# A change to a kernel

A Trainium2 kernel in raw Bass. Each change is traced through the code before it is run; then its result is given, and at the end why.

## The inputs

From the reference program:

~~~python
D_MODEL = 1024
BATCH = 1
SEQ = 256
DEPTH = 2
DEC_BATCH = 8
DEC_SEQ = 4
PAST_LEN = 2048
PAGE_SIZE = 128
N_A_LAYERS = DEPTH // 2
N_B_LAYERS = DEPTH - N_A_LAYERS
N_DENSE = (DEPTH + 1) // 2
N_MOE = DEPTH // 2
CONV_WIDTH = 31
N_HEADS = 16
HEAD_DIM = 64
N_KV_HEADS = 4
GROUP = N_HEADS // N_KV_HEADS
BLOCK = 64
TOP_N = 16
WINDOW = 512
CMP_HIDDEN = 2 * HEAD_DIM
FORCE_SCORE = 1e4
Q_BLOCK = 32
N_BUCKETS = 32
MAX_EXACT = N_BUCKETS // 2
MAX_DISTANCE = 128
D_FF = 2816
N_EXPERTS = 8
TOP_K_EXPERTS = 2
D_FF_EXPERT = 2816
KV_SLOTS = 6
PAGED_SLOTS = 4
EPS = 1e-6
NEG = -1e30
TINY = 1e-30
kernel_name = "yoco_conformer_conv_nsa_decoder_step"
~~~

The reference program's inputs, by name, type and shape:

~~~text
x_prompt: float32 [1, 256, 1024]
x_sample: float32 [8, 4, 1024]
cache_kv: float32 [160, 128, 4, 4, 64]
state_win_kv: float32 [8, 512, 2, 4, 64]
state_conv: float32 [1, 8, 30, 1024]
page_table: int32 [8, 16]
norm_mix: float32 [2, 1024]
norm_ffn: float32 [2, 1024]
norm_kv: float32 [1024]
norm_final: float32 [1024]
conv_w_pw1: float32 [1, 1024, 2048]
conv_b_pw1: float32 [1, 2048]
conv_w_dw: float32 [1, 31, 1024]
conv_b_dw: float32 [1, 1024]
conv_ln_g: float32 [1, 1024]
conv_ln_b: float32 [1, 1024]
conv_w_pw2: float32 [1, 1024, 1024]
conv_b_pw2: float32 [1, 1024]
w_kv: float32 [1024, 1536]
cmp_pos: float32 [2, 64, 64]
cmp_w1: float32 [2, 4096, 128]
cmp_w2: float32 [2, 128, 64]
nsa_w_in: float32 [1, 1024, 1072]
nsa_w_out: float32 [1, 1024, 1024]
rel_bias: float32 [32, 16]
ffn_w_gate: float32 [1, 1024, 2816]
ffn_w_up: float32 [1, 1024, 2816]
ffn_w_down: float32 [1, 2816, 1024]
moe_w_router: float32 [1, 1024, 8]
moe_w_gate: float32 [1, 8, 1024, 2816]
moe_w_up: float32 [1, 8, 1024, 2816]
moe_w_down: float32 [1, 8, 2816, 1024]
~~~

## The kernel

This version passes the check below. Parts that the changes do not touch are left out, as marked.

~~~python
import math
from contextlib import ExitStack
import numpy as np
import concourse.bass as bass
from concourse import mybir
F32 = mybir.dt.float32
I32 = mybir.dt.int32
ALU = mybir.AluOpType
ACT = mybir.ActivationFunctionType
AXX = mybir.AxisListType.X
P = 128
D = 1024
# ... lines 13 to 19 left out
NH, HD, NKV, G = 16, 64, 4, 4
KVC = NKV * HD
# ... lines 22 to 24 left out
NFREE = NBLK - 2
NBK = 32
DFF, FC = 2816, 22
NE = 8
GC = 3 * NH
EPS, NEG, TINY, FORCE = 1e-6, -1e30, 1e-30, 1e4
PAIRS = NB // 2
RING = 5
# ... lines 33 to 40 stand in the diff
    nf = np.maximum(n, 1).astype(np.float32)
    large = 16 + (np.log(nf / 16) / math.log(128 / 16) * 16).astype(np.int32)
    return np.where(n < 16, n, np.minimum(large, NBK - 1))
def constants():
    c = {}
    c["ident"] = np.eye(P)
    c["flip"] = np.eye(P)[::-1]
    y = np.arange(TOE)
    oh = np.zeros((NBK + 1, TOE))
# ... lines 50 to 53 left out
    q = np.arange(TP)
    ohc = np.zeros((NBK, 2, 4, P))
    mc = np.zeros((P, 2, 4))
    for qt in range(2):
        for n in range(4):
            d = q[qt * P:(qt + 1) * P] - (n * BLOCK + BLOCK - 1)
            ohc[bucket(d), qt, n, np.arange(P)] = 1
# ... lines 61 to 63 left out
    r = np.arange(P)
    rb, rh, rt = r // 64, (r // 4) % 16, r % 4
    def onehot(pos):
        m = np.zeros((4, NBK, len(pos)))
        for t in range(4):
            m[t, bucket(PAST + t - pos), np.arange(len(pos))] += 1
            m[t, NBK - 1] -= 1
        return m.reshape(P, -1)
    c["oh_smp"] = np.concatenate([onehot(np.arange(PAST - WIN, PAST)),
                                  onehot(PAST + np.arange(TSN) % TS),
                                  onehot(np.arange(NBLK) * BLOCK + BLOCK - 1)], 1)
    c["last_bucket"] = (np.arange(P) % NBK == NBK - 1).astype(float)[:, None]
    c["own_token"] = (np.arange(P)[:, None] // NBK == np.arange(4)[None]).astype(float)
    kb, kt = np.arange(TSN) // TS, np.arange(TSN) % TS
    mn = np.zeros((P, PAIRS, TSN))
    sel = np.zeros((TSN, PAIRS, P))
    for pr in range(PAIRS):
        mn[:, pr] = np.where((kb[None] == 2 * pr + rb[:, None]) & (kt[None] <= rt[:, None]), 0, NEG)
# ... lines 82 to 84 left out
    c["mask_win"] = np.where(np.arange(4)[None] >= rt[:, None], 0, NEG)
    c["row_head"] = (rh[:, None] == np.arange(16)[None]).astype(float)
    c["row_half"] = (rh[:, None] // 4 % 2 == np.arange(2)[None]).astype(float)
    c["same_kv"] = ((r[:, None] // 16 == r[None] // 16) & (rt[:, None] == rt[None])).astype(float)
    i = np.arange(NFREE)
    c["earlier"] = np.broadcast_to((i[None] < i[:, None]).reshape(1, -1), (P, NFREE * NFREE))
# ... lines 91 to 96 stand in the diff
def build(nc, a, out):
    ctx = ExitStack()
    with ctx:
        sem_names = {}
        def sem(name):
            if name not in sem_names:
                sem_names[name] = ctx.enter_context(nc.semaphore(name))
            return sem_names[name]
        base0 = ctx.enter_context(nc.sbuf_tensor("arena", [P, ARENA // 4], F32))
        cursor = [0]
        def view(off, *shape, parts=P):
            n = int(np.prod(shape))
# ... lines 109 to 115 left out
        def take(*shape, parts=P):
            off = cursor[0]
            cursor[0] += int(np.prod(shape))
            return view(off, *shape, parts=parts)
# ... lines 120 to 194 left out
        edge = take(NFREE)
# ... lines 196 to 200 left out
        biasc = take(2, 4, NH)
        wr = take(KD, NE)
        before = take(P)
# ... lines 204 to 209 stand in the diff
        ohtoe = take(TOE, parts=NBK + 1)
        rel33 = take(NH, parts=NBK + 1)
        ohcp = take(8, P, parts=NBK)
# ... lines 213 to 278 left out
        Ye = take(D)
# ... lines 280 to 297 left out
        rkB = take(3, NE, NE)
        HT = He.rearrange("p a b -> p (a b)")
        key8 = take(NE)
        rank8 = take(NE)
        place = take(2, NE)
        cap8 = take(NE)
        room8 = take(NE)
        sort8 = take(NE, NE)
# ... lines 306 to 314 left out
        Hs = sqflat[:, 0:8 * P].rearrange("p (a c) -> p a c", a=2)
        es = sqflat[:, 8 * P:16 * P].rearrange("p (a c) -> p a c", a=2)
# ... lines 317 to 322 left out
        zero = view(top_l0, D)
# ... lines 324 to 326 left out
        ps = ctx.enter_context(nc.psum_tensor("ps", [P, 8, 512], F32))
        xg_dram = nc.dram_tensor("xg_scratch", [(3 * NE + 2) * P, D], F32, kind="Internal").ap()
        yg_dram = nc.dram_tensor("yg_scratch", [3 * NE * P, D], F32, kind="Internal").ap()
# ... lines 330 to 334 left out
        def cols(w, c0, slot, n=256):
# ... lines 336 to 340 left out
        for j in range(4):
            for half in range(2):
                plan.append(lambda s, c=half * D + j * 256: cols(a["conv_w_pw1"][0], c, s))
        for u in range(11):
            for w in ("ffn_w_gate", "ffn_w_up"):
                plan.append(lambda s, w=w, c=u * 256: cols(a[w][0], c, s))
        for k in range(11):
            plan.append(rows2(a["ffn_w_down"][0], k))
        for j in range(6):
            plan.append(lambda s, c=j * 256: cols(a["w_kv"], c, s))
        def win_slot(s, pr, gg):
            w = a["nsa_w_in"][0]
            v = s.rearrange("p (k g q d) -> p k g q d", k=KD, g=2, q=2)
            return [(v[:, :, g2, q, :], w[:, c0:c0 + HD].rearrange("(k p) n -> p k n", p=P))
                    for q in range(2) for g2 in range(2)
                    for c0 in [512 * pr + 256 * q + HD * (2 * gg + g2)]]
        for pr in range(2):
            for gg in range(2):
                plan.append(lambda s, pr=pr, gg=gg: win_slot(s, pr, gg))
        def wout_slot(s, c0):
            w = a["nsa_w_out"][0][:, c0:c0 + 256].rearrange("(p q g d) n -> p q d g n", p=2, q=2, g=4)
            v = s.rearrange("x (p g n) -> x p g n", p=2, g=4)
            return [(v[64 * q:64 * q + 64, pr], w[pr, q]) for pr in range(2) for q in range(2)]
        for j in range(4):
            plan.append(lambda s, c=j * 256: wout_slot(s, c))
        NPRE = len(plan)
        full = [sem(f"ring_full{s}") for s in range(RING)]
        counts, need = [0] * RING, []
        for g, f in enumerate(plan):
            s = g % RING
            counts[s] += 16 * len(f(ring[:, s, :]))
            need.append((s, counts[s]))
        mfull = [(full[s], counts[s]) for s in range(RING)] + [(sem(f"kv_in{u}"), (PAIRS - 1) * (64 if u < 8 else 32))
                                                              for u in range(0, 10, 2)] + [(sem("kv_first0"), 4 * 64 + 32)]
        M0 = -(-NPRE // RING) * RING
# ... lines 376 to 383 stand in the diff
            def __call__(self, ins):
                self.n += 1
# ... lines 386 to 405 left out
        def kv_unit(eng, page, pr, u):
# ... lines 407 to 412 left out
            elif pr == 1 and u < 5:
                eng.wait_ge(sem("prompt_done"), 1)
            elif pr == 1:
# ... lines 416 to 432 left out
        def _(sp):
            def weights(g0, g1):
                for g in range(g0, g1):
                    if g >= RING:
                        sp.wait_ge(slot_used, g - RING + 1)
# ... lines 438 to 443 left out
            sp.dma_start(pagesI, a["page_table"].rearrange("b n -> (b n)").unsqueeze(0)).then_inc(sem("pt_in"), 16)
# ... lines 445 to 453 left out
            sp.wait_ge(slot_used, 8)
# ... lines 455 to 469 left out
            sp.wait_ge(sem("y_put"), YZERO)
# ... lines 471 to 479 left out
            def expert_slot(e, turn, k):
                slot = mslots[k % MRING]
                if k < 22:
                    w = a["moe_w_up" if k % 2 else "moe_w_gate"][0]
                    c0 = (k // 2) * 256
# ... lines 485 to 491 left out
            def expert_slots(e, turn, k0=0):
                for k in range(k0, 33):
                    last = k - MRING
                    sp.wait_ge(slot_used, turn * EPAD + (M0 + (4 * (last // 4) + 4 if 0 <= last < 20 else last + 1)))
                    expert_slot(e, turn, k)
            def experts(j, turn):
                e = sp.value_load(orderI[0:1, bass.ds(j, 1)], min_val=0, max_val=NE - 1)
                expert_slots(bass.ds(e, 1), turn)
            sp.wait_ge(sem("o_ready"), PAIRS)
            for k in range(MRING):
                if k < RING:
                    sp.wait_ge(slot_used, M0 + k - RING + 1)
# ... lines 504 to 520 left out
        def _(gp):
# ... lines 522 to 552 left out
            nc.gpsimd.memset(zero, 0.0).then_inc(sem("zero_made"), 1)
            gp.wait_ge(sem("zero_made"), 1)
            for b in range(3 * NE + 2):
                gp.dma_start(xg_dram[b * P:(b + 1) * P, :], zero).then_inc(sem("xg_zero"), 16)
            gp.wait_ge(sem("xg_zero"), 26 * 16)
            gp.wait_ge(sem("y_put"), YZERO)
# ... lines 559 to 579 left out
        def _(act):
# ... lines 581 to 613 left out
            for u in range(4):
                act.wait_ge(slot_used, START["pw1"] + 2 * u + 2)
# ... lines 616 to 622 left out
            def hidden_out(b):
                act.wait_ge(sem("cmp_used"), b + 1)
                bk = 2 * (b % 2)
                sc.activation(hid, ps[:, bk:bk + 2, 0:P], ACT.Copy).then_inc(sem("hid_ev"), 1)
# ... lines 627 to 633 left out
            def blocks_out(b):
                act.wait_ge(sem("co_mm"), b + 1)
                sc.activation(kcT[:, :, b, :], ps[:, 5, 0:2 * NBLK].rearrange("p (a b) -> p a b", a=2), ACT.Copy)
                sc.activation(vc[:, b, :], ps[0:NBLK, 5, 256:256 + KVC], ACT.Copy).then_inc(sem("co_ev"), 1)
# ... lines 638 to 640 left out
            for j in range(4):
                q = slice(32 * j, 32 * j + 1)
                ins = sc.activation(pz[q], ps[q, 6:8, 0:P], ACT.Copy)
            ins.then_inc(sem("pz_ready"), 1)
            act.wait_ge(sem("pb_mm"), 1)
            sc.activation(pbias, ps[:, 5, 254:256], ACT.Copy).then_inc(sem("pb_ready"), 1)
# ... lines 647 to 649 left out
            for b in range(1, NB - 1):
                hidden_out(b)
                if b == NB - 2:
                    act.wait_ge(sem("ln_sum"), 1)
                    sc.activation(rstd, ps[:, 6, 0:T], ACT.Copy, scale=1.0 / D).then_inc(sem("ln_mean"), 1)
# ... lines 655 to 659 left out
            for c in range(KD):
                if c % (KD // 2) == 0:
                    act.wait_ge(sem("ln_hat"), 1 + c // (KD // 2))
                sc.activation(xnT[:, c, :], acc[:, c, :], ACT.Silu, scale=vec[:, LNG + c:LNG + c + 1],
# ... lines 664 to 667 left out
                   .then_inc(sem("w1p_in"), 16)
                act.dma_start(w2[:, kvi, :], a["cmp_w2"][kvi]).then_inc(sem("w1p_in"), 16)
            act.wait_ge(sem("pw2_mm"), 4)
# ... lines 671 to 677 stand in the diff
                act.dma_start(dst, a[name].rearrange("p (a b) -> p a b", a=dst.shape[1])).then_inc(sem("in_att"), 16)
            for t in range(4):
                act.dma_start(rel4[32 * t:32 * t + 32, :], a["rel_bias"]).then_inc(sem("in_att"), 16)
            act.dma_start(wgate, a["nsa_w_in"][0][:, D:D + GC].rearrange("(k p) n -> p k n", p=P))\
               .then_inc(sem("in_att"), 16)
            act.dma_start(wr, a["moe_w_router"][0].rearrange("(k p) n -> p k n", p=P)).then_inc(sem("in_att"), 16)
            norm(1)
            hidden_act(NB - 1)
            def tails_out(j):
                act.wait_ge(sem("convo_mm"), j + 1)
                n, bk = (30 if j == 0 else 120), (2, 6, 2)[j]
                sc.activation(convo[0:n, j, :], ps[0:n, bk:bk + 2, :].rearrange("p a b -> p (a b)"), ACT.Copy)\
# ... lines 690 to 694 left out
            for u in range(11):
                act.wait_ge(slot_used, START["ffn"] + 2 * u + 2)
                if u >= 2:
                    act.wait_ge(sem("ffn_ev"), u - 1)
                bk = 4 * (u % 2)
                sc.activation(e0[:, u % 2], ps[:, bk:bk + 2, 0:T], ACT.Silu).then_inc(sem("ffn_exp"), 1)
# ... lines 701 to 708 stand in the diff
            act.wait_ge(sem("toe_ev"), 1)
            act.dma_start(toe_dram, toe).then_inc(sem("toe_out"), 16)
            act.wait_ge(sem("toe_out"), 16)
# ... lines 712 to 714 left out
            for j in range(6):
                act.wait_ge(slot_used, START["kv"] + j + 1)
                bk = 4 * (j % 2)
                sc.activation(kv[:, 0:2, j * KVC:(j + 1) * KVC], ps[:, bk:bk + 2, 0:KVC], ACT.Copy)
                for r in range(4):
                    c0 = j * KVC + r * HD
                    ins = sc.activation(kv[0:TSN, 2, c0:c0 + HD], ps[32 * r:32 * r + 32, bk + 2, 0:HD], ACT.Copy)
# ... lines 722 to 732 left out
            for s in range(2):
                act.wait_ge(sem("kt_mm"), s + 1)
                sc.activation(KT[:, s], ps[:, 4 + 2 * s:6 + 2 * s, 0:T], ACT.Copy).then_inc(sem("kt_ev"), 1)
# ... lines 736 to 740 left out
            for j in range(4):
                act.wait_ge(slot_used, START["win"] + j + 1)
# ... lines 743 to 756 left out
            sc.activation(part, ps[:, 0, 0:P], ACT.Copy).then_inc(sem("pch_ready"), 1)
            act.wait_ge(sem("pcmp_used"), 2)
            sc.activation(chid, ps[:, 1, 0:16], ACT.Silu, bias=pbias[:, 0:1])
            sc.activation(chidV, ps[:, 1, 16:32].rearrange("p (k n) -> p k n", k=NKV).unsqueeze(2).to_broadcast([P, NKV, NH, 4]),
                          ACT.Silu, bias=pbias[:, 1:2]).then_inc(sem("pch_ready"), 1)
# ... lines 762 to 772 left out
            def pa_turned(i):
                w, nk = i % 2, P * (i % 2 + 1)
                act.wait_ge(sem("pa_tr"), i + 2)
                sc.activation(PTp[:, w].rearrange("p (q i) c -> p q (i c)", q=2)[:, :, 0:2 * nk],
                              ps[:, 4:6, 0:2 * nk], ACT.Copy).then_inc(sem("pa_pt"), 1)
# ... lines 778 to 784 left out
            sc.activation(PTc, ps[0:64, 6, 0:2 * P].rearrange("p (a b) -> p a b", a=2), ACT.Copy).then_inc(sem("pa_pt"), 1)
# ... lines 786 to 796 left out
            for pr in range(PAIRS):
# ... lines 798 to 816 left out
                sc.activation(PTn, ps[0:TSN, 4, 0:3 * P].rearrange("p (a b) -> p a b", a=3), ACT.Copy)\
# ... lines 818 to 820 left out
            for t, (t0, n) in enumerate(TILES):
                act.wait_ge(sem("xr_mm"), t + 1)
                bk = 2 * (t % 2)
                sc.activation(Xn[0:n, t, :], ps[0:n, bk:bk + 2, :].rearrange("p a b -> p (a b)"), ACT.Copy)\
# ... lines 825 to 829 left out
            for t, (t0, n) in enumerate(TILES):
                act.wait_ge(sem("hn_mm"), t + 1)
                bk = 2 * (t % 2)
                sc.activation(hN[0:n, t, :], ps[0:n, bk:bk + 2, :].rearrange("p a b -> p (a b)"), ACT.Copy)\
                  .then_inc(sem("hn_ev"), 1)
            def rows_in(n):
                act.wait_ge(sem("xt_mm"), n)
                sc.activation(XeT, ps[:, 0:2, :].rearrange("p a (b c) -> p (a b) c", c=P), ACT.Copy).then_inc(sem("xe_ev"), 1)
            def next_rows(n):
                act.dma_start(XeN, xg_dram[bass.ds(n * P, P), :] if not isinstance(n, int) else xg_dram[n * P:(n + 1) * P, :])\
# ... lines 840 to 844 left out
            def experts(turn):
                for u in range(11):
                    v = turn * 11 + u
                    act.wait_ge(slot_used, turn * EPAD + (M0 + 2 * u + 2))
                    act.wait_ge(sem("gu_ev"), v + 1)
                    sc.activation(ee[:, u % 2], ps[:, 2 + u % 2, 0:2 * P], ACT.Silu).then_inc(sem("gu_exp"), 1)
# ... lines 851 to 899 stand in the diff
                act.wait_ge(sem("summed"), t + 1)
                sc.activation(Gs[0:n, t, 0, :], hN[0:n, t, :], ACT.Square, accum_out=ssq[0:n, t:t + 1])\
# ... lines 902 to 908 left out
        def _(dve):
# ... lines 910 to 977 left out
            every = rstd.unsqueeze(1).to_broadcast([P, KD // 2, T])
# ... lines 979 to 994 left out
            for u in range(11):
                dve.wait_ge(sem("ffn_exp"), u + 1)
                e, bk = e0[:, u % 2], 4 * (u % 2)
                v.tensor_tensor(Hf[:, 2 * u:2 * u + 2, :], e, ps[:, bk + 2:bk + 4, 0:T], ALU.mult)\
# ... lines 999 to 1005 stand in the diff
                            ownt.unsqueeze(1).unsqueeze(1).to_broadcast([P, 2, NH, 4]), ALU.mult)\
             .then_inc(sem("rb_ready"), 1)
# ... lines 1008 to 1013 left out
            for kvi in range(2):
                c0 = 80 * kvi
                first, second = (ident[:, c:c + 16].rearrange("p (b k) -> p k b", k=NKV) for c in (c0, c0 + 32))
                ins = v.tensor_tensor(fold[:, kvi, :].rearrange("p (k b) -> p k b", k=NKV), first, second, ALU.add)
# ... lines 1018 to 1022 left out
            link(v.tensor_tensor(biasc, ps[:, 4, 0:8 * NH].rearrange("p (a b c) -> p a b c", a=2, b=4),
                                 mneg.unsqueeze(3).to_broadcast([P, 2, 4, NH]), ALU.add))
# ... lines 1025 to 1034 left out
            for pr in range(PAIRS):
                dve.wait_ge(sem("gs_mm"), PAIRS)
                tmp = small[:, 16:64].rearrange("p (h b) -> p h b", h=NH)
                link(v.tensor_tensor(tmp, ps[:, 6, pr * GC:(pr + 1) * GC].rearrange("p (h b) -> p h b", h=NH),
                                     rowh.unsqueeze(2).to_broadcast([P, NH, 3]), ALU.mult))
# ... lines 1040 to 1049 left out
            def blocks_in():
# ... lines 1051 to 1054 left out
                v.tensor_tensor(Pc, Pc, mc.unsqueeze(3).to_broadcast([P, 2, NH, 4]), ALU.subtract)                 .then_inc(sem("pa_max"), 1)
            def blocks_out():
# ... lines 1057 to 1062 left out
                v.tensor_tensor(Pc, Pc, cs.unsqueeze(3).to_broadcast([P, 2, NH, 4]), ALU.mult).then_inc(sem("pa_p"), 1)
# ... lines 1064 to 1068 left out
            def back(i):
# ... lines 1070 to 1077 left out
                v.tensor_tensor(Sp[:, w, :, :, 0:nk], Sp[:, w, :, :, 0:nk],
                                each.unsqueeze(3).to_broadcast([P, 2, 2, nk]), ALU.mult).then_inc(sem("pa_p"), 1)
# ... lines 1080 to 1098 left out
            def blocks(pr):
# ... lines 1100 to 1102 left out
                v.tensor_reduce(sm[:, 0:1], x, AXX, ALU.max, negate=True).then_inc(sem("sc_max"), 1)
# ... lines 1104 to 1121 left out
            for pr in range(PAIRS):
# ... lines 1123 to 1145 left out
                v.tensor_reduce(sm[:, 4:5], smx[:, 5:7], AXX, ALU.max, negate=True).then_inc(sem("s_max"), 1)
# ... lines 1147 to 1172 left out
            for j in range(4):
                dve.wait_ge(slot_used, START["wout"] + j + 1)
# ... lines 1175 to 1184 left out
            v.tensor_reduce(m8[:, :, 0:1], lg, AXX, ALU.max, negate=True).then_inc(sem("rt_max"), 1)
            si, sj = lg.unsqueeze(3).to_broadcast([P, 3, NE, NE]), lg.unsqueeze(2).to_broadcast([P, 3, NE, NE])
            link(v.tensor_tensor(rkB, sj, si, ALU.is_equal))
            for t in range(3):
                ins = v.tensor_tensor(rkB[:, t], rkB[:, t], earl8.rearrange("p (a b) -> p a b", a=NE), ALU.mult)
            v.tensor_tensor(rkA, sj, si, ALU.is_gt)
            link(v.memset(small[:, 6:7], 0.0))
            link(v.tensor_tensor(rkA, rkA, rkB, ALU.add))
            link(v.tensor_reduce(rk8, rkA, AXX, ALU.add))
            v.tensor_scalar(mk8, rk8, 2.0, None, ALU.is_lt).then_inc(sem("mk_ready"), 1)
            dve.wait_ge(sem("mk_ready"), 1)
            v.memset(cap8[:, 0:1], float(P))
            v.memset(place[:, :, 0:1], 0.0)
            link(v.memset(pfx, 0.0))
            dve.wait_ge(sem("pfx_mm"), 1)
            v.tensor_copy(pfx[:, 0:2, :], ps[:, 5, 0:16].rearrange("p (t e) -> p t e", t=2))
            link(v.tensor_copy(pfx[0:TSN, 2, :], ps[0:TSN, 5, 16:24]))
# ... lines 1202 to 1223 stand in the diff
            link(v.tensor_tensor(place[:, 0], place[:, 1], cap8, ALU.add))
            link(v.tensor_tensor(far[:, 0], far[:, 0], far[:, 1], ALU.add))
            link(v.tensor_tensor(pfx, pfx, place[:, 0].unsqueeze(1).to_broadcast([P, 3, NE]), ALU.add))
            link(v.tensor_tensor(pfx, pfx, far[:, 0], ALU.add))
            for j in range(2):
                ins = v.tensor_scalar(pick[:, :, j, :], rk8, float(j), None, ALU.is_equal)
            link(ins)
            gath = rkA.rearrange("p t a b -> p t (a b)")[:, :, 0:2 * NE].rearrange("p t (j e) -> p t j e", j=2)
            link(v.tensor_tensor(gath, pick, pfx.unsqueeze(2).to_broadcast([P, 3, 2, NE]), ALU.mult))
            link(v.tensor_reduce(rid, gath, AXX, ALU.add))
            v.tensor_copy(ridI, rid.rearrange("p t j -> p (t j)")).then_inc(sem("rid_ready"), 1)
            row = place[0:1, 1]
            link(v.tensor_tensor(sort8[0:1], row.unsqueeze(1).to_broadcast([1, NE, NE]),
                                 erow[0:1].unsqueeze(2).to_broadcast([1, NE, NE]), ALU.is_equal))
            link(v.tensor_tensor(sort8[0:1], sort8[0:1], erow[0:1].unsqueeze(1).to_broadcast([1, NE, NE]), ALU.mult))
            link(v.tensor_reduce(order8[0:1], sort8[0:1], AXX, ALU.add))
# ... lines 1240 to 1242 left out
            link(v.tensor_reduce(m8[:, :, 1:2], pe8, AXX, ALU.add))
            link(v.reciprocal(m8[:, :, 1:2], m8[:, :, 1:2]))
            link(v.tensor_tensor(comb, pe8, m8[:, :, 1:2].to_broadcast([P, 3, NE]), ALU.mult))
            link(v.tensor_tensor(pick, pick, comb.unsqueeze(2).to_broadcast([P, 3, 2, NE]), ALU.mult))
            link(v.tensor_reduce(wgt, pick, AXX, ALU.add))
            link(v.tensor_tensor(key8, ps[:, 5, 24:32], cap8, ALU.subtract))
            link(v.tensor_reduce(flagf, key8, AXX, ALU.max))
            v.tensor_scalar(flag, flagf, 0.0, None, ALU.is_gt).then_inc(sem("flag_ready"), 1)
            def experts(e, turn):
                for u in range(11):
                    g = turn * 11 + u
                    dve.wait_ge(sem("gu_exp"), g + 1)
                    x, bk = ee[:, u % 2], 2 + u % 2
                    if u == 0:
                        dve.wait_ge(slot_used, turn * EPAD + M0)
                    v.tensor_tensor(He[:, 2 * u:2 * u + 2, :], x,
# ... lines 1259 to 1277 stand in the diff
                with dve.Fori(1, 3, 1) as r:
                    with dve.Fori(0, NE, 1) as e:
                        turn = r * NE + e
                        experts(e, turn)
# ... lines 1282 to 1297 left out
        def _(pe):
# ... lines 1299 to 1345 left out
            def gated(name, g0, units, first, second):
                for u in range(units):
# ... lines 1348 to 1350 left out
                    for j, off in enumerate((first, second)):
# ... lines 1352 to 1354 left out
                        ins.then_inc(slot_used, 1)
# ... lines 1356 to 1359 left out
            def hidden(b, d0, d1):
                if d0 == 0:
                    name, before = ("cmp_in0", 0) if b == 0 else ("cmp_inB", b // 2) if b % 2 else ("cmp_inA", b // 2 - 1)
                    pe.wait_ge(sem(name), (before + 1) * NPG * 16)
# ... lines 1364 to 1455 left out
            for k in range(11):
                w = slot(START["down"] + k).rearrange("p (k n) -> p k n", k=2)
                for kk in range(2):
                    for c in range(KD):
                        ins = mm(ps[:, c, 0:T], w[:, kk, c * P:(c + 1) * P], Hf[:, 2 * k + kk, :],
# ... lines 1461 to 1467 stand in the diff
                mm(ps[:, 4, j * NH:(j + 1) * NH], ohcp[:, j, :], rel33[0:NBK, :], start=True, stop=True)
            mm(ps[:, 5, 0:1], RB, lastb, start=True, stop=True).then_inc(sem("bias_mm"), 1)
            fresh.append(("norm_out", 2 * KD))
            for j in range(6):
# ... lines 1472 to 1486 left out
                ins.then_inc(slot_used, 1)
            pe.wait_ge(sem("kv_ev"), 6)
            for s in range(2):
                for pr in range(2):
                    for t, (t0, n) in enumerate(TILES):
                        c0 = (2 + 2 * s) * KVC + pr * P
                        ins = tr(ps[:, 4 + 2 * s + pr, t0:t0 + n], kv[0:n, t, c0:c0 + P], ident[0:n, 0:n])
                ins.then_inc(sem("kt_mm"), 1)
            pe.wait_ge(sem("xq_ready"), 1)
            for j in range(4):
# ... lines 1497 to 1502 left out
                ins.then_inc(slot_used, 1)
# ... lines 1504 to 1570 left out
            def pv(i):
# ... lines 1572 to 1579 left out
                for br in range(2):
                    for kt in range(qt + 1):
                        for q in range(2):
                            c0 = (3 + 2 * br) * KVC + (2 * pr + q) * HD
# ... lines 1584 to 1616 left out
            def ktr(pr, u):
# ... lines 1618 to 1624 left out
                for a2 in range(2):
                    for n in range(4):
                        c0 = k0 + n * KVC + a2 * P
# ... lines 1628 to 1707 left out
            for j in range(4):
# ... lines 1709 to 1711 left out
                ins.then_inc(slot_used, 1 if j < 3 else 1 + M0 - NPRE)
# ... lines 1713 to 1751 left out
            def eslot(turn, k):
                filled, first = mfull[k % MRING]
                pe.wait_ge(filled, turn * 48 + (first + 16 * (k // MRING + 1)))
                return mslots[k % MRING]
            def experts(turn):
                pe.wait_ge(sem("xe_ev"), turn + 1)
                for u in range(11):
                    pe.wait_ge(sem("gu_ev"), turn * 11 + (u + 1))
                    bk = 2 + u % 2
                    for j in range(2):
                        w = cols_view(eslot(turn, 2 * u + j))
                        for c in range(2):
                            dst = ps[:, bk, (2 * j + c) * P:(2 * j + c + 1) * P]
                            for k in range(KD):
                                ins = mm(dst, w[:, k, c * P:(c + 1) * P], XeT[:, k, :], start=(k == 0), stop=(k == KD - 1))
                        ins.then_inc(slot_used, 1)
                rows_in(turn + 2)
                pe.wait_ge(sem("y_ev"), turn + 1)
                pe.wait_ge(sem("gu_ev"), turn * 11 + 13)
                for k in range(11):
                    w = eslot(turn, 22 + k).rearrange("p (k n) -> p k n", k=2)
                    for kk in range(2):
                        for c in range(2):
                            ins = mm(ps[:, 4 + c, :], He[:, 2 * k + kk, :], w[:, kk, 512 * c:512 * (c + 1)],
                                     start=(k == 0 and kk == 0), stop=(k == 10 and kk == 1))
                    ins.then_inc(slot_used, 1 if k < 10 else 1 + EPAD - 33)
            pe.wait_ge(sem("hn_ev"), 3)
# ... lines 1779 to 1785 stand in the diff
                    pe.wait_ge(sem("gu_ev"), turn * 11 + (u + 3))
# ... lines 1787 to 1798 stand in the diff
                    return HT[:, c0:c0 + 32]
                pe.wait_ge(sem("xe_ev"), turn + 1)
                for u in range(11):
# ... lines 1802 to 1804 left out
                    for k in range(KD):
                        for j in range(4):
# ... lines 1807 to 1825 stand in the diff
                                ins = mm(ps[quarter(j), bk, 2 * P:4 * P], XeT[:, k, quarter(2)], (held, pair)[r][m][:, k, :],
                                         start=(k == 0), stop=(k == KD - 1), skip_group_check=True)
                        ins.then_inc(slot_used, 3)
                rows_in(turn + 2)
                pe.wait_ge(sem("y_ev"), turn + 1)
                for k in range(11):
                    if k == 1:
                        columns_out(10)
                    if k in (0, 10):
# ... lines 1835 to 1852 stand in the diff
                with pe.Fori(1, 3, 1) as r:
                    with pe.Fori(0, NE, 1) as e:
                        experts(r * NE + e)
# ... lines 1856 to 1874 left out
~~~

## The check

Each version is built for the chip and then run in the instruction-level simulator with its race detector on. The run must end, and the outputs must be finite and agree with the reference within bounds. A version can fail by a data race, a semaphore race, a deadlock, NaN or inf, wrong values, a read of memory that it has not written, or a refusal by the build. The simulator fills memory that was never written with NaN and refuses most reads of bytes that still belong to an earlier tile.

## Change 1, to the kernel above

~~~diff
--- before.py
+++ after.py
@@ -33,8 +33,12 @@
 SLOT = 2048
 EPAD = 33
 MRING = 11
-CAP = P - 32
-YZERO = 21 * 16
+CAPS = (128, 96, 96, 128, 96, 96, 128, 96)
+SMALL = [j for j in range(NE) if CAPS[j] < P]
+YZERO = (16 + len(SMALL)) * 16
+YPUT = [YZERO]
+for _c in CAPS:
+    YPUT.append(YPUT[-1] + 16 * (3 if _c == P else _c // 32))
 TOE = 2 * P + P - 1
 def bucket(dist):
     n = np.maximum(dist, 0)
@@ -91,6 +95,9 @@
     c["rank_edge"] = np.broadcast_to((i - (NFREE - 1 - (TOPN - 3))).reshape(1, -1), (P, NFREE))
     c["before"] = (np.arange(P)[:, None] < np.arange(P)[None]).astype(float)
     c["earlier8"] = np.broadcast_to((np.arange(8)[None] < np.arange(8)[:, None]).reshape(1, -1), (P, 64))
+    others = sorted(range(1, NE), key=lambda j: (-CAPS[j], j))
+    ranks = np.concatenate([np.arange(NE - 1), [P * j for j in others], [CAPS[j] for j in others]])
+    c["places"] = np.broadcast_to(ranks[None], (P, 3 * (NE - 1)))
     c["expert_row"] = np.broadcast_to(P * np.arange(NE)[None], (P, NE))
     c = {k: np.ascontiguousarray(v, np.float32) for k, v in c.items()}
     return c
@@ -204,6 +211,7 @@
         flip = take(P)
         earl8 = take(64)
         erow = take(NE)
+        ranked = take(3, NE - 1)
         assert cursor[0] * 4 <= ARENA
         C1 = CC - 2900
         cursor[0] = C1
@@ -376,8 +384,12 @@
         START = dict(pw1=0, ffn=8, down=30, kv=41, win=47, wout=51)
         assert START["wout"] + 4 == NPRE
         slot_used = sem("slot_used")
-        HROW = [(4 if u % 2 else 3 if u == 10 else 2) * P for u in range(11)]
-        HCOL = [(384 * (u // 2) + 128 * (u % 2), 384 * (u // 2) + 128 * (u % 2) + HROW[u] // 2) for u in range(11)]
+        def hrow(ng, u):
+            return P * (2 if ng == 2 else 4 if u % 2 else 3 if u == 10 else 2)
+        def hcol(ng, u):
+            return 128 * u if ng == 2 else 384 * (u // 2) + 128 * (u % 2)
+        def y_before(turn):
+            return YPUT[turn] if isinstance(turn, int) else turn * 48 + (YPUT[NE] - 48 * NE)
         class Link:
             def __init__(self, eng, name):
                 self.eng, self.sem, self.n, self.off = eng, sem(name), 0, None
@@ -671,7 +683,7 @@
             for dst, name in [(ohs, "oh_smp"), (lastb, "last_bucket"), (ownt, "own_token"), (maskw, "mask_win"),
                               (rowh, "row_head"), (rowhalf, "row_half"), (samekv, "same_kv"), (flip, "flip"),
                               (ohtoe, "oh_toe"), (rel33[0:NBK, :], "rel_bias"),
-                              (before, "before"), (earl8, "earlier8"), (erow, "expert_row"), (edge, "rank_edge")]:
+                              (before, "before"), (earl8, "earlier8"), (erow, "expert_row"), (ranked.rearrange("p a b -> p (a b)"), "places"), (edge, "rank_edge")]:
                 act.dma_start(dst, a[name]).then_inc(sem("in_att"), 16)
             for dst, name in [(maskn, "mask_new"), (rowt, "row_token"), (earlier, "earlier"), (ohcp, "oh_cmp_p"),
                               (maskc, "mask_cmp_p")]:
@@ -701,8 +713,8 @@
             act.wait_ge(sem("zero_made"), 1)
             for b in range(NE, 3 * NE):
                 act.dma_start(yg_dram[b * P:(b + 1) * P, :], zero).then_inc(sem("y_put"), 16)
-            for b in (1, 2, 4, 5, 7):
-                act.dma_start(yg_dram[b * P + CAP:(b + 1) * P, :], zero[0:P - CAP]).then_inc(sem("y_put"), 16)
+            for b in SMALL:
+                act.dma_start(yg_dram[b * P + CAPS[b]:(b + 1) * P, :], zero[0:P - CAPS[b]]).then_inc(sem("y_put"), 16)
             norm(2)
             act.wait_ge(sem("toe_mm"), 1)
             sc.activation(toe, ps[0:NH, 3, 0:TOE], ACT.Copy).then_inc(sem("toe_ev"), 1)
@@ -851,49 +863,48 @@
                 rows_in(turn + 2)
                 next_rows(turn + 2)
                 act.wait_ge(slot_used, turn * EPAD + (M0 + 33))
-                act.wait_ge(sem("y_put"), turn * 48 + YZERO)
+                act.wait_ge(sem("y_put"), y_before(turn))
                 sc.activation(Ye, ps[:, 4:6, :].rearrange("p a b -> p (a b)"), ACT.Copy).then_inc(sem("y_ev"), 1)
                 act.wait_ge(sem("y_ev"), turn + 2)
                 for r0, n in ((0, 48), (48, 48), (96, 32)):
                     act.dma_start(yg_dram[bass.ds(turn * P + r0, n), :], Ye[r0:r0 + n, :]).then_inc(sem("y_put"), 16)
-            def fewer(n, turn):
+            def fewer(n, turn, ng):
                 def columns_in(u):
-                    c0, c1 = HCOL[u]
+                    c0, cn = hcol(ng, u), hrow(ng, u) // 2
                     act.wait_ge(sem("ht_mm"), n * 11 + (u + 1))
-                    sc.activation(HT[:, c0:c1], ps[:, 7, 64:64 + c1 - c0], ACT.Copy).then_inc(sem("ht_ev"), 1)
+                    sc.activation(HT[:, c0:c0 + cn], ps[:, 7, 64:64 + cn], ACT.Copy).then_inc(sem("ht_ev"), 1)
                 for u in range(11):
                     if u:
                         columns_in(u - 1)
-                    act.wait_ge(slot_used, turn * EPAD + (M0 + (2 * u + 2 if u % 2 or u == 10 else 2 * u + 1)))
+                    act.wait_ge(slot_used, turn * EPAD + (M0 + (2 * u + 1 if ng == 3 and u % 2 == 0 and u < 10 else 2 * u + 2)))
                     act.wait_ge(sem("gu_ev"), turn * 11 + (u + 1))
-                    sc.activation(es[64:, u % 2, 0:HROW[u]], ps[0:64, 2 + u % 2, 0:HROW[u]], ACT.Silu)\
+                    sc.activation(es[64:, u % 2, 0:hrow(ng, u)], ps[0:64, 2 + u % 2, 0:hrow(ng, u)], ACT.Silu)\
                       .then_inc(sem("gu_exp"), 1)
                 rows_in(turn + 2)
                 next_rows(turn + 2)
                 columns_in(10)
                 act.wait_ge(slot_used, turn * EPAD + (M0 + 33))
-                act.wait_ge(sem("y_put"), turn * 48 + YZERO)
-                y = Ye[:, 0:3 * 256].rearrange("p (g c) -> p g c", g=3)
-                sc.activation(y, ps[:, 4:7, 0:256], ACT.Copy).then_inc(sem("y_ev"), 1)
+                act.wait_ge(sem("y_put"), y_before(turn))
+                y = Ye[:, 0:ng * 256].rearrange("p (g c) -> p g c", g=ng)
+                sc.activation(y, ps[:, 4:4 + ng, 0:256], ACT.Copy).then_inc(sem("y_ev"), 1)
                 act.wait_ge(sem("y_ev"), turn + 2)
-                for g in range(3):
+                for g in range(ng):
                     act.dma_start(yg_dram[bass.ds(turn * P + 32 * g, 32), :].rearrange("t (j c) -> j t c", j=4), y[:, g, :])\
                        .then_inc(sem("y_put"), 16)
-            with act.Fori(0, 2, 1) as h:
-                experts(h * 3)
-                with act.Fori(0, 2, 1) as s:
-                    fewer(h * 2 + s, h * 3 + (s + 1))
-            experts(6)
-            fewer(4, 7)
+            for j in range(NE):
+                if CAPS[j] == P:
+                    experts(j)
+                else:
+                    fewer(SMALL.index(j), j, CAPS[j] // 32)
             act.wait_ge(sem("flag_ready"), 1)
             over = act.value_load(flag[0:1, 0:1], min_val=0, max_val=1)
             with act.If(over):
                 with act.Fori(1, 3, 1) as r:
                     with act.Fori(0, NE, 1) as e:
                         experts(r * NE + e)
-                act.wait_ge(sem("y_put"), YZERO + 3 * NE * 48)
+                act.wait_ge(sem("y_put"), YPUT[NE] + 2 * NE * 48)
                 act.wait_ge(sem("xe_in"), (3 * NE + 2) * 16)
-            act.wait_ge(sem("y_put"), YZERO + NE * 48)
+            act.wait_ge(sem("y_put"), YPUT[NE])
             act.wait_ge(sem("xe_in"), (NE + 2) * 16)
             act.sem_inc(sem("y_all"), 1)
             for t, (t0, n) in enumerate(TILES):
@@ -999,7 +1010,7 @@
                  .then_inc(sem("ffn_ev"), 1)
             dve.wait_ge(slot_used, START["down"] + 11)
             link(v.tensor_tensor(hT, hT, ps[:, :, 0:T], ALU.add))
-            dve.wait_ge(sem("in_att"), 25 * 16)
+            dve.wait_ge(sem("in_att"), 26 * 16)
             v.memset(rel33[NBK:NBK + 1, :], NEG)
             v.tensor_tensor(RB.rearrange("p (b h t) -> p b h t", b=2, h=NH),
                             rel4.unsqueeze(1).unsqueeze(3).to_broadcast([P, 2, NH, 4]),
@@ -1202,22 +1213,20 @@
             count = ps[:, 5, 24:32]
             link(v.scalar_tensor_tensor(out=key8, in0=count, scalar=float(NE * P), in1=erow, op0=ALU.mult, op1=ALU.subtract))
             others = slice(1, NE)
-            order = sort8[:, others, others]
-            link(v.tensor_tensor(order, key8[:, others].unsqueeze(1).to_broadcast([P, NE - 1, NE - 1]),
-                                 key8[:, others].unsqueeze(2).to_broadcast([P, NE - 1, NE - 1]), ALU.is_gt))
-            r7, c7, k7, first, second = (x[:, others] for x in (rank8, cap8, key8, place[:, 0], place[:, 1]))
-            link(v.tensor_reduce(r7, order, AXX, ALU.add))
-            v.tensor_scalar(c7, r7, 2.0, float(P - CAP), ALU.is_lt, ALU.mult)
-            v.tensor_scalar(second, r7, 0.0, 4.0, ALU.is_equal, ALU.mult)
-            v.tensor_scalar(k7, r7, 1.0, 6.0, ALU.is_equal, ALU.mult)
-            link(v.scalar_tensor_tensor(out=first, in0=r7, scalar=4.0, in1=r7, op0=ALU.is_ge, op1=ALU.add))
-            v.tensor_scalar(c7, c7, float(CAP), None, ALU.add)
-            v.tensor_tensor(k7, k7, second, ALU.add)
-            link(v.scalar_tensor_tensor(out=first, in0=r7, scalar=6.0, in1=first, op0=ALU.is_ge, op1=ALU.add))
+            order, key7 = sort8[:, others, others], key8[:, others]
+            link(v.tensor_tensor(order, key7.unsqueeze(1).to_broadcast([P, NE - 1, NE - 1]),
+                                 key7.unsqueeze(2).to_broadcast([P, NE - 1, NE - 1]), ALU.is_gt))
+            link(v.tensor_reduce(rank8[:, others], order, AXX, ALU.add))
+            link(v.tensor_tensor(order, rank8[:, others].unsqueeze(2).to_broadcast([P, NE - 1, NE - 1]),
+                                 ranked[:, 0].unsqueeze(1).to_broadcast([P, NE - 1, NE - 1]), ALU.is_equal))
+            picked = rkB.rearrange("p t a b -> p (t a b)")[:, 0:2 * (NE - 1) ** 2].rearrange("p (i a b) -> p i a b", i=2, a=NE - 1)
+            for i in range(2):
+                ins = v.tensor_tensor(picked[:, i], order, ranked[:, 1 + i].unsqueeze(1).to_broadcast([P, NE - 1, NE - 1]), ALU.mult)
+            link(ins)
+            v.tensor_reduce(cap8[:, others], picked[:, 1], AXX, ALU.add)
+            link(v.tensor_reduce(place[:, 1, others], picked[:, 0], AXX, ALU.add))
             v.tensor_scalar(room8, cap8, -1.0, float(NE * P), ALU.mult, ALU.add)
-            link(v.scalar_tensor_tensor(out=first, in0=first, scalar=-1.0, in1=k7, op0=ALU.add, op1=ALU.add))
             link(v.tensor_tensor(pfx, pfx, cap8.unsqueeze(1).to_broadcast([P, 3, NE]), ALU.subtract))
-            link(v.tensor_scalar(place[:, 1], place[:, 0], float(P), None, ALU.mult))
             link(v.tensor_scalar(far[:, 1], pfx, float(P), float((NE - 1) * P), ALU.is_ge, ALU.mult))
             link(v.scalar_tensor_tensor(out=far[:, 0], in0=pfx, scalar=0.0, in1=room8.unsqueeze(1).to_broadcast([P, 3, NE]),
                                         op0=ALU.is_ge, op1=ALU.mult))
@@ -1259,19 +1268,18 @@
                                     ps[:, bk, 2 * P:].rearrange("p (a b) -> p a b", a=2), ALU.mult)\
                      .then_inc(sem("gu_ev"), 1)
             link(v.memset(Hs[0:64], 0.0))
-            def fewer(n, turn):
+            def fewer(n, turn, ng):
                 for u in range(11):
                     dve.wait_ge(sem("gu_exp"), turn * 11 + (u + 1))
                     if u >= 2:
                         dve.wait_ge(sem("ht_mm"), n * 11 + (u - 1))
-                    v.tensor_tensor(Hs[64:, u % 2, 0:HROW[u]], es[64:, u % 2, 0:HROW[u]], ps[64:, 2 + u % 2, 0:HROW[u]],
+                    v.tensor_tensor(Hs[64:, u % 2, 0:hrow(ng, u)], es[64:, u % 2, 0:hrow(ng, u)], ps[64:, 2 + u % 2, 0:hrow(ng, u)],
                                     ALU.mult).then_inc(sem("gu_ev"), 1)
-            with dve.Fori(0, 2, 1) as h:
-                experts(h, h * 3)
-                with dve.Fori(0, 2, 1) as s:
-                    fewer(h * 2 + s, h * 3 + (s + 1))
-            experts(2, 6)
-            fewer(4, 7)
+            for j in range(NE):
+                if CAPS[j] == P:
+                    experts(j, j)
+                else:
+                    fewer(SMALL.index(j), j, CAPS[j] // 32)
             dve.wait_ge(sem("flag_ready"), 1)
             over = dve.value_load(flag[0:1, 0:1], min_val=0, max_val=1)
             with dve.If(over):
@@ -1461,7 +1469,7 @@
                                  start=(k == 0 and kk == 0), stop=(k == 10 and kk == 1))
                 ins.then_inc(slot_used, 1)
             norm_sums(2, acc)
-            pe.wait_ge(sem("in_att"), 25 * 16)
+            pe.wait_ge(sem("in_att"), 26 * 16)
             pe.wait_ge(sem("rb_ready"), 1)
             mm(ps[0:NH, 3, 0:TOE], rel33, ohtoe, start=True, stop=True).then_inc(sem("toe_mm"), 1)
             for j in range(8):
@@ -1779,7 +1787,7 @@
             rows_in(1)
             pe.sem_inc(sem("y_ev"), 1)
             pe.sem_inc(sem("gu_ev"), 2)
-            def fewer(n, turn):
+            def fewer(n, turn, ng):
                 def quarter(j):
                     return slice(32 * j, 32 * j + 32)
                 def columns_out(u):
@@ -1787,12 +1795,14 @@
                     if u:
                         pe.wait_ge(sem("ht_ev"), n * 11 + u)
                     tr(ps[:, 7, 0:P], Hs[:, u % 2, 0:P], ident)
-                    for b in range(1, HROW[u] // P):
+                    for b in range(1, hrow(ng, u) // P):
                         ins = tr(ps[:, 7, 64 + 64 * b:2 * 64 + 64 * b], Hs[64:, u % 2, b * P:(b + 1) * P], ident[64:, 64:])
                     ins.then_inc(sem("ht_mm"), 1)
                 def rows(g, u, kk):
                     c0 = 384 * (u // 2)
-                    if u == 10:
+                    if ng == 2:
+                        c0 = 128 * u + 64 * kk + 32 * g
+                    elif u == 10:
                         c0 += 64 * kk + 32 * g if g < 2 else 2 * 64 + 32 * kk
                     else:
                         c0 += 2 * 64 * (u % 2) + 64 * kk + 32 * g if g < 2 else 4 * 64 + 64 * kk + 32 * (u % 2)
@@ -1807,19 +1817,21 @@
                             m, g = divmod(j, 2)
                             ins = mm(ps[quarter(j), bk, 0:2 * P], XeT[:, k, quarter(g)], pair[m][:, k, :], start=(k == 0),
                                      stop=(k == KD - 1), skip_group_check=True)
-                    if u % 2 == 0 and u < 10:
+                    if ng == 2:
+                        ins.then_inc(slot_used, 2)
+                    elif u % 2 == 0 and u < 10:
                         ins.then_inc(slot_used, 1)
                         held = pair
                     if u:
                         columns_out(u - 1)
-                    if u == 10:
+                    if ng == 3 and u == 10:
                         for k in range(KD):
                             for j in range(4):
                                 m, h = divmod(j, 2)
                                 ins = mm(ps[quarter(j), bk, 2 * P:3 * P], XeT[:, k, quarter(2)], pair[m][:, k, h * P:(h + 1) * P],
                                          start=(k == 0), stop=(k == KD - 1), skip_group_check=True)
                         ins.then_inc(slot_used, 2)
-                    elif u % 2:
+                    elif ng == 3 and u % 2:
                         for k in range(KD):
                             for j in range(4):
                                 m, r = divmod(j, 2)
@@ -1835,18 +1847,17 @@
                         pe.wait_ge(sem("ht_ev"), n * 11 + (10 if k == 0 else 11))
                     w = eslot(turn, 22 + k).rearrange("p (k n) -> p k n", k=2)
                     for kk in range(2):
-                        for g in range(3):
+                        for g in range(ng):
                             for j in range(4):
                                 ins = mm(ps[quarter(j), 4 + g, 0:256], rows(g, k, kk),
                                          w[:, kk, 256 * j:256 * (j + 1)], start=(k == 0 and kk == 0), stop=(k == 10 and kk == 1),
                                          skip_group_check=True)
                     ins.then_inc(slot_used, 1 if k < 10 else 1 + EPAD - 33)
-            with pe.Fori(0, 2, 1) as h:
-                experts(h * 3)
-                with pe.Fori(0, 2, 1) as s:
-                    fewer(h * 2 + s, h * 3 + (s + 1))
-            experts(6)
-            fewer(4, 7)
+            for j in range(NE):
+                if CAPS[j] == P:
+                    experts(j)
+                else:
+                    fewer(SMALL.index(j), j, CAPS[j] // 32)
             pe.wait_ge(sem("flag_ready"), 1)
             over = pe.value_load(flag[0:1, 0:1], min_val=0, max_val=1)
             with pe.If(over):
~~~

### Trace

1. The hunks in order.
 - Constants: `CAP` becomes `CAPS`, `SMALL`, `YZERO`, `YPUT`.
 - `constants()` gains `c["places"]`, [128, 21].
 - `ranked = take(3, NE - 1)` adds 84 bytes per partition after `erow`.
 - `HROW`/`HCOL` become `hrow`, `hcol`, and `y_before` is new.
 - The ACT loads gain one DMA on `in_att`.
 - The zero fill of `yg_dram` uses `SMALL`.
 - ACT `fewer` takes `ng`; the `Fori` loops become a Python loop; the `y_put` waits change.
 - The DVE wait on `in_att` becomes 26*16.
 - The DVE placement arithmetic (`order`, `rank8`, `cap8`, `place`) is replaced, with `rkB` as scratch.
 - DVE `fewer` and its loop change.
 - The PE wait on `in_att` changes; PE `fewer`, `rows`, the `slot_used` increments and the loop change.

2. Constants. `CAPS` is 96 at 1, 2, 4, 5, 7, so `SMALL` = [1,2,4,5,7] and `YZERO` = (16+5)*16 = 336, the old 21*16. For capacity 128 `YPUT` adds 48; for 96 it adds 16*(96//32) = 48. So `YPUT` = 336, 384, ..., `YPUT[8]` = 720. For a register turn, `y_before` gives turn*48 + 720 - 384 = turn*48 + 336, the old expression. The final waits are 720 = 336+8*48, and 720+768 = 1488 = 336+24*48. All equal the old values. The zero fill issues 16 DMAs for blocks 8 to 23 and 5 more with `zero[0:32]`, 21 in total.

3. Which width does each turn use? `CAPS[j] // 32` is 3 for every small turn, so `ng` is always 3 and no `ng == 2` branch is taken.
 - `hrow(3, u)` is 256 at u=0, 512 at u=1, 256 at u=2, 384 at u=10: the old `HROW`.
 - `hcol(3, u)` is 0, 128, 384, ..., 1920 at u=10. With `cn` half of `hrow`, the ends are 128, 384, 512, ..., 2112, equal to the old pairs.

4. `in_att`. The first list had 14 entries (8 on its first two lines, 2, then 4) and now has 15. The others are 5 masks, 4 `rel4` DMAs, `wgate` and `wr`: 15+5+4+2 = 26, and 26*16 is what both printed waits ask. Each needs every DMA to finish, so partial completions of a different DMA cannot satisfy it, which is the hazard the Trainium skill's DMA page describes for a semaphore shared by DMAs in flight. Whether a left-out line waits on `in_att` cannot be seen.

5. Is `ranked` filled before its first read? Its source is `c["places"]`: 7 ranks, 7 starts, 7 capacities, 21 values on 128 rows. The destination is `ranked` flattened to [P, 21], same shape and dtype. DVE passes `dve.wait_ge(sem("in_att"), 26 * 16)` well before the router code, so the bytes have landed. Space: 21 floats follow `erow`, with the assert after them; `cursor[0] = C1` then resets the cursor, so no later `take` moves. `ARENA` and the earlier takes are left out, so neither the total nor whether another phase's view covers the 84 bytes can be formed.

6. Placement values. `others` sorted by (-CAPS, j) is 3, 6, 1, 2, 4, 5, 7. Starts are 384, 768, 128, 256, 512, 640, 896; capacities are 128, 128, 96, 96, 96, 96, 96.
 - Old code: first = r + (r>=4) + (r>=6) - 1 + 4*(r==0) + 6*(r==1). Rank 0 gives 3, rank 1 gives 6, rank 2 gives 1, rank 3 gives 2, rank 4 gives 4, rank 5 gives 5, rank 6 gives 7. Times 128 this is the same list.
 - Old capacity: 96 + 32 for r < 2, again the same.
 - Could a rank tie break the one-hot? `key8` is count*1024 minus 128*j, distinct for every j, and the integers are small enough for exact fp32. Every row of the equality matrix then has exactly one 1.
 - Axes: the second `order[a, b]` compares `rank8[a]` with `ranked[:, 0][b]`, `picked[i][a, b]` multiplies by `ranked[1+i][b]`, and the X reduction sums over b. The result is indexed by expert a, as needed.

7. Column 0. The old code computed `place[:, 1]` in full from `place[:, 0]`; the new one writes only columns 1 to 7. Who writes `place[:, 1, 0]`? `v.memset(place[:, :, 0:1], 0.0)` covers both planes, and `cap8[:, 0:1]` is set to 128. So `place[:, 1] + cap8` reads only written bytes. The full `place[:, 0]` is written by that add before pfx reads it.

8. DVE hazards, since the Trainium skill's Vector page warns that DRAIN does not make a same-engine read-after-write safe.
 - `order` is written with `link`, then reduced with `link`, then overwritten with `link`. The two multiplications into `picked` end in `link(ins)`; waiting for the second also covers the first on the in-order queue.
 - The `cap8` reduction is unlinked, but the following `place` reduction is linked. `room8` and the linked `pfx` subtraction come after it, so `cap8` is complete when read.
 - `room8` is unlinked, but the linked `pfx` operation and the linked `far[:, 1]` stand between it and the `far[:, 0]` read.
 - The removed link on `place[:, 1]` has a successor: the linked `place` reduction precedes the addition into `place[:, 0]`.

9. Is `rkB` free as scratch? It has 3*64 = 192 floats; `picked` needs 2*49 = 98. Its last printed reader is `link(v.tensor_tensor(rkA, rkA, rkB, ALU.add))`, before `rk8`. `gath` lives in `rkA`, so it is not touched. If the left-out `far` shared these bytes, its first write still comes after both reductions, the second of them linked. Operands are fp32 SBUF views at partition 0 with at most two free dimensions, so the two-input quadrant hazard is absent.

10. Loops. The old order was experts 0, small 1, 2, experts 3, small 4, 5, experts 6, small 7. The new loop gives the same. `SMALL.index(j)` is 0, 1, 2, 3, 4 for j = 1, 2, 4, 5, 7; the old h*2+s was 0, 1, 2, 3, then 4. ACT, DVE and PE use the same mapping. DVE `experts(e, turn)` reads `e` nowhere in its body, so passing j rather than h is harmless. Integer turns were already used for 6 and 7; `next_rows` handles them.

11. PE counts at `ng` = 3. Even u < 10 adds 1 to `slot_used`, odd u adds 3, u = 10 adds 2: 5+15+2 = 22. The 11 down units add 10+1 because EPAD-33 is 0, giving 33. ACT waits: u=0 for M0+1, u=1 for M0+4, u=2 for M0+5, u=10 for M0+22; cumulative PE values are 1, 4, 5, 22. `held = pair` is set on even u before its odd use. `ht_mm` advances 11 per small turn: n=0 ends at 11, and n=4 starts waiting at 45. No cycle arises.

12. PSUM and outputs. `ps[:, 4:4 + ng, 0:256]` is banks 4 to 6 and `Ye[:, 0:768]` is the old view. Three stores per small turn raise `y_put` by 48, so turn 1 waits for 384, turn 7 for 672, and the last store reaches 720.

13. The change generalises the capacities with unchanged values, so the forecast is a pass. The riskiest new accesses are the `picked` scratch in `rkB`, closed by the earlier linked addition and by `link(ins)`, and the read of `ranked`, closed by the 26*16 wait. What remains is the unseen arena limit and any unseen overlap of the 84 bytes.

Verdict before the run: it passes the check (chance of passing: 90 in 100).

### Result

The version passed the check. It also gave the right result on a Trainium2 chip.

## Why change 1 passed

A near version failed with a semaphore race:

~~~text
SemaphoreRace: DVE (I-6031) waits for semaphore $181 in_att >= 400, which can be met by Activation (I-4278) (incremented it to 16), Activation (I-4279) (incremented it to 32), Activation (I-4280) (incremented it to 48), Activation (I-4281) (incremented it to 64), Activation (I-4282) (incremented it to 80), Activation (I-4283) (incremented it to 96), Activation (I-4284) (incremented it to 112), Activation (I-4285) (incremented it to 128), Activation (I-4286) (incremented it to 144), Activation (I-4287) (incremented it to 160), Activation (I-4288) (incremented it to 176), Activation (I-4289) (incremented it to 192), Activation (I-4290) (incremented it to 208), Activation (I-4291) (incremented  [cut]
~~~

From that version to this one:

~~~diff
--- before.py
+++ after.py
@@ -1011,5 +1011,5 @@
             dve.wait_ge(slot_used, START["down"] + 11)
             link(v.tensor_tensor(hT, hT, ps[:, :, 0:T], ALU.add))
-            dve.wait_ge(sem("in_att"), 25 * 16)
+            dve.wait_ge(sem("in_att"), 26 * 16)
             v.memset(rel33[NBK:NBK + 1, :], NEG)
             v.tensor_tensor(RB.rearrange("p (b h t) -> p b h t", b=2, h=NH),
@@ -1470,5 +1470,5 @@
                 ins.then_inc(slot_used, 1)
             norm_sums(2, acc)
-            pe.wait_ge(sem("in_att"), 25 * 16)
+            pe.wait_ge(sem("in_att"), 26 * 16)
             pe.wait_ge(sem("rb_ready"), 1)
             mm(ps[0:NH, 3, 0:TOE], rel33, ohtoe, start=True, stop=True).then_inc(sem("toe_mm"), 1)
~~~

The place most likely to break was `in_att`. The added `(ranked.rearrange("p a b -> p (a b)"), "places")` makes the first load list 15 entries. With 5 loads in the second list, 4 of `rel4`, `wgate` and `wr`, that is 26 DMAs, each adding 16: a total of 416.

The waits `dve.wait_ge(sem("in_att"), 26 * 16)` and `pe.wait_ge(sem("in_att"), 26 * 16)` ask for the whole total, so no increment can be missing. The kernel before the change had 25 DMAs and waits at 400, again the whole total.

The near version kept 400 with 26 DMAs. Its message names DVE (I-6031) waiting for `in_att >= 400`, "which can be met by" a list of Activation DMAs. Any one load, `ranked` or `rel33` for example, could still be in flight. The PE wait had the same defect, but the printed part of the message names only DVE.

The deciding rule comes from the message and the Trainium skill's DMA page: DMAs need not complete in issue order, and engine increments of DMAs sharing a semaphore mix, so only the full sum proves that every load has landed. Wrong data on a chip from the near version is likely possible, but not run.

The trace in hindsight. The forecast was right. Step 4 decided it: 15+5+4+2 = 26, and both printed waits ask for 26*16 = 416. The recount agrees on `YPUT` ending at 720, the start list 3, 6, 1, 2, 4, 5, 7, the 98 of 192 floats of `rkB`, and the `slot_used` sum 5+15+2+11 = 33.

Steps 4, 5, 9 and 13 left points open on lines not printed: another `in_att` wait, `ARENA` and the lifetime of the 84 bytes, and where `far` lies. The pass shows that the build had room and that the check met no fault from these; the run on the chip gave the right result.

To carry over. When a load is added to a group of DMAs that share one semaphore, the simple cure is to recount the group and raise every wait on it, on each engine, to the new full total, unless the wait need not cover the added load and that load's increments are ordered after the wait or after the increments that it counts.
